# A change to a kernel

A Trainium2 kernel in raw Bass. Each change is traced through the code before it is run; then its result is given, and at the end why.

## The inputs

From the reference program:

~~~python
D_MODEL = 1024
BATCH = 1
SEQ = 256
DEPTH = 2
CHUNK = 64
MIX_WIDTH = D_MODEL
RWKV_HEADS = 8
RWKV_HEAD_DIM = 64
RWKV_WIDTH = RWKV_HEADS * RWKV_HEAD_DIM
DECAY_LORA = 64
ICL_LORA = 64
GATE_LORA = 128
RWKV_IN = 3 * RWKV_WIDTH + DECAY_LORA + ICL_LORA + GATE_LORA
RET_HEADS = 4
RET_QK_DIM = 64
RET_V_DIM = 128
RET_QK_WIDTH = RET_HEADS * RET_QK_DIM
RET_V_WIDTH = RET_HEADS * RET_V_DIM
RET_IN = 2 * RET_QK_WIDTH + 2 * RET_V_WIDTH
PROJ_WIDTH = RWKV_IN + RET_IN
D_FF = 2816
ROPE_BASE = 10000.0
NORM_EPS = 1e-6
LN_X_EPS = 64e-5
HEAD_DIM = 64
A_Q_HEADS = 8
A_KV_HEADS = 2
A_GROUP = A_Q_HEADS // A_KV_HEADS
WINDOW = 128
BLOCK = 128
ROPE_THETA = 500000.0
ROPE_DIM = HEAD_DIM // 4
A_WIDTH = A_Q_HEADS * HEAD_DIM
KV_WIDTH = A_KV_HEADS * HEAD_DIM
B_GROUPS = 8
B_GROUP_DIM = 64
B_WIDTH = B_GROUPS * B_GROUP_DIM
CHUNK_2 = 128
EVEN_IN_WIDTH = A_WIDTH + 2 * KV_WIDTH + 2 * B_WIDTH
EVEN_MIX_WIDTH = A_WIDTH + B_WIDTH
POOL_WINDOWS = (2, 4, 8, 16)
MEM_LEN = 256
def setup_inputs(seed=0):
    out = dict(first_inputs(seed))
    for name, value in second_inputs(seed + 1).items():
        if name != "x":
            out[name + "_2"] = value
    return out
def setup_inputs(seed=0):
    import zlib
    import numpy as np
    out = dict(_drawn_inputs(seed))
    spreads = {}
    factors = {'ln_x_b': 2.745,
     'l0_sinks_2': 8.0,
     'l0_sgu_ln_g_2': 2.97,
     'l0_sgu_ln_b_2': 8.0,
     'l1_ln3_b_2': 2.861}
    for name, (base, spread) in spreads.items():
        noise = np.random.default_rng([zlib.crc32(name.encode()), seed]).standard_normal(out[name].shape)
        drawn = base * np.exp(spread * noise) if base else spread * noise
        out[name] = __import__('jax').numpy.asarray(drawn.astype(out[name].dtype))
    for name, factor in factors.items():
        out[name] = (out[name] * factor).astype(out[name].dtype)
    return out
~~~

## The kernel

This version passes the check below. Parts that the changes do not touch are left out, as marked.

~~~python
from contextlib import ExitStack
import numpy as np
import concourse.bass as bass
from concourse import mybir
F32 = mybir.dt.float32
F32R = mybir.dt.float32r
BF16 = mybir.dt.bfloat16
I32 = mybir.dt.int32
ALU = mybir.AluOpType
ACT = mybir.ActivationFunctionType
AX = mybir.AxisListType
ds = bass.ds
P = 128
D = 1024
S = 256
NT = S // P
KB = D // P
DEPTH = 2
FF = 2816
# ... lines 20 to 32 left out
STEPS_FFN = FF // P
TURNS_FFN = STEPS_FFN // 2
T_IDENT, T_CUMI, T_CUMX, T_TOT, T_LMASK, T_LEV, T_ROT, T_DIST = 0, 128, 256, 384, 392, 904, 1672, 1800
# ... lines 36 to 46 left out
W0 = 448
# ... lines 48 to 51 left out
NE = 16
# ... lines 53 to 67 left out
PAIR_CHUNKS = 12
PC = PAIR_CHUNKS * NP
NSLOT = 3
UNIT_BANKS = (0, 1, 2, 3, 5, 6)
# ... lines 72 to 109 left out
    to = np.arange(S)[None, :]
# ... lines 111 to 120 left out
    r[:, R_ID:R_ID + NE] = np.arange(NE)
    r[:, R_RANK:R_RANK + NE * NE] = np.arange(NE * NE) // NE
    return t.astype(np.float32)
VEC_LAYER = 63
RSQ = 7
# ... lines 126 to 132 stand in the diff
NORMS = 3 * DEPTH + 1
MASKS = ((0, 0), (1, 0), (0, 1), (1, 1)) + tuple((lev, hf) for lev in range(2, 6) for hf in range(2))
SHIFTS = 5
LAST_TURN = 20
def both_blocks(nc, A, out):
    ctx = ExitStack()
    with ctx:
        def sb(name, shape, dt=F32):
            return ctx.enter_context(nc.sbuf_tensor(name, shape, dt))
        def sem(name):
            return ctx.enter_context(nc.semaphore(name))
        PS = ctx.enter_context(nc.psum_tensor("PS", [P, 8, 512], F32))
        tab = sb("tab", [P, T_RES])
        x = sb("x", [P, NT, D])
        xn_at = nc.sbuf_base
        xn = sb("xn", [P, NT, D])
# ... lines 149 to 154 stand in the diff
        gain = sb("gain", [P, 2, D])
        raw = sb("raw", [P, 3, 2, 1024])
        whi = sb("whi", [P, 3, 1024], F32R)
        wlo = sb("wlo", [P, 3, 1024], F32R)
        gs = sb("gs", [P, 2, S])
        h32 = sb("h32", [P, 2, S])
        hTh = sb("hTh", [P, 2, S], F32R)
        hTl = sb("hTl", [P, 2, S], F32R)
        rws = sb("rws", [P, KB, 2, NE], F32R)
        zero = sb("zero", [P, 512], BF16)
        rs_in = sb("rs_in", [P, 16])
        rs_out = sb("rs_out", [P, 16])
        neg_half = sb("neg_half", [P, 16])
        spare16 = sb("spare16", [P, 16])
        root = sb("root", [P, NT])
        gainT = sb("gainT", [P, 3 * KB])
        gainT_all = sb("gainT_all", [P, NORMS * KB])
        bonus = sb("bonus", [P, 16])
        decC = sb("decC", [P, 16])
        proj_at = nc.sbuf_base
        proj = sb("proj", [P, NT, PROJ])
        par = sb("par", [P, 5, RW])
        RA_at = nc.sbuf_base
        RA = sb("RA", [P, 5376])
        RB_at = nc.sbuf_base
        RB = sb("RB", [P, 5888])
        gt = sb("gt", [P, NT, RW])
        tl_at = nc.sbuf_base
        tl = sb("tl", [P, 4, NT, RW])
        at = nc.alloc_sbuf_tensor_at
        memh = at("memh", [P, KB, S], F32R, offset=proj_at)
        meml = at("meml", [P, KB, S], F32R, offset=proj_at + 4 * KB * S)
        xrh = at("xrh", [P, NT, D], F32R, offset=xn_at)
        xrl = at("xrl", [P, NT, D], F32R, offset=tl_at)
        pick = at("pick", [P, NT, SLOTS], F32R, offset=gain_at)
        pickT = at("pickT", [P, NB, S], F32R, offset=RA_at + 4 * 2048)
        xgh = at("xgh", [P, KB, LARGE], F32R, offset=proj_at)
        xgl = at("xgl", [P, KB, LARGE], F32R, offset=RB_at)
        pairs_at = (proj_at + 4 * KB * LARGE, RB_at + 4 * KB * LARGE)
        xgp = [at(f"xgp{n}", [P, KB, 2 * P], F32, offset=pairs_at[n]) for n in range(2)]
# ... lines 195 to 211 left out
        ident = tab[:, T_IDENT:T_IDENT + P]
# ... lines 213 to 221 left out
        root_row = RB[:, 3072:3328]
        scaled = RB[:, 3328:4352].rearrange("p (j n) -> p j n", j=2)
# ... lines 224 to 277 left out
        iota, before, ones = (rt_tab[:, c0:c0 + P] for c0 in (R_IOTA, R_BEFORE, R_ONE))
# ... lines 279 to 313 left out
        xT_dve = sem("xT_dve")
        rw_split = sem("rw_split")
        mem_split = sem("mem_split")
        raw_in = [[sem(f"{m}_in{n}") for n in range(2)] for m in ("gate", "up", "down")]
        hi_done = [sem(f"{m}_hi") for m in ("gate", "up", "down")]
        lo_done = [sem(f"{m}_lo") for m in ("gate", "up", "down")]
        used = [sem(f"{m}_used") for m in ("gate", "up", "down")]
# ... lines 321 to 324 left out
        root_spread = sem("root_spread")
        gu_scaled = sem("gu_scaled")
        silu_ready = sem("silu_ready")
        h_ready = sem("h_ready")
        hT_ready = sem("hT_ready")
# ... lines 330 to 332 left out
        chunk_used = sem("chunk_used")
# ... lines 334 to 450 left out
        def hold(eng, signal, value):
            eng.wait_ge(signal, value)
            eng.sem_inc(paces[eng.engine], 1)
        def chain(eng, signal, start):
            def step(ins):
                step.n += 1
                ins.then_inc(signal, 1)
                eng.wait_ge(signal, start + step.n)
# ... lines 459 to 464 left out
        def _(sp):
            sp.dma_start(ident, A["tables"][:, T_IDENT:T_IDENT + P]).then_inc(start_in, 16)
# ... lines 467 to 545 left out
            for l in range(DEPTH):
# ... lines 547 to 601 left out
                def pair_load(c):
                    p, part, slot = c // PAIR_CHUNKS, c % PAIR_CHUNKS, c % NSLOT
# ... lines 604 to 610 left out
                    for e in range(2):
                        dst = ring[2 * slot + e][:]
                        if part < 8:
                            sp.dma_start(dst.rearrange("p (k f) -> p k f", k=2), half_of("e_up" if part < 4 else "e_gate", at_p[e], part % 4)).then_inc(p_in[slot], 16)
                        else:
                            sp.dma_start(dst, rows_of(at_p[e], part - 8)).then_inc(p_in[slot], 16)
# ... lines 617 to 666 left out
        def _(pool):
# ... lines 668 to 671 left out
            with pool.Fori(0, DEPTH) as l:
# ... lines 673 to 676 left out
                for t in range(NT):
                    for lev, hf in MASKS:
# ... lines 679 to 686 left out
                        nc.gpsimd.tensor_tensor(Aoff[lev % 2][:, hs], Lm[:, hs, 0:P], mask.unsqueeze(1).to_broadcast([P, 4, P]),
                                                ALU.mult).then_inc(aoff_ready, 1)
                    rsqrt(RSQ * l + 3 + t, 0, RH)
                rsqrt(RSQ * l + 5, RH, 2 * RH)
                rsqrt(RSQ * l + 6, 0, NT, root)
            rsqrt(RSQ * DEPTH, 0, NT, root)
            rsqrt(RSQ * DEPTH + 1, 0, 16)
            with pool.Fori(0, 3 * DEPTH) as k:
                for t in range(NT):
                    rsqrt(RSQ * DEPTH + 2 + 2 * k + t, t, t + 1)
        @block.scalar
        def _(act):
# ... lines 699 to 702 left out
            def turn_split(r):
                for b in range(4):
                    act.wait_ge(xT_psum, 4 * r + b + 1)
                    nc.scalar.activation(xTh[:, 2 * b:2 * b + 2, :].rearrange("p k s -> p (k s)"), PS[:, 4 + b, :], ACT.Copy).then_inc(xT_act, 1)
            def turn_scaled(r, gains, banks=range(4), at=4):
                for b in banks:
                    act.wait_ge(xT_psum, 4 * r + b + 1)
                    for i in range(2):
                        k = 2 * b + i
                        last = nc.scalar.activation(xTh[:, k, :], PS[:, at + b, i * S:(i + 1) * S], ACT.Copy, scale=gains[:, k:k + 1])
# ... lines 713 to 715 left out
                    nc.scalar.activation(xn[:, t], x[:, t], ACT.Square, scale=1.0 / 32, accum_out=rs_in[:, t:t + 1]).then_inc(sq_done, 1)
            def split(m, turn, j, slot=None, past=0):
                act.wait_ge(raw_in[m][j], 16 * (turn + past) + 16)
                if slot is None:
                    act.wait_ge(used[m], 2 * turn + j + 1)
# ... lines 721 to 748 stand in the diff
                n = 0
                def split_e():
                    nonlocal n
                    act.wait_ge(e_raw_in(n), 16 * (t_end + NC // NRAW * l + n // NRAW + 1))
                    if n < 3:
                        act.wait_ge(used[n], 2 * t_end + 1)
                    elif n < NW:
# ... lines 756 to 760 left out
                def silu_e(i):
                    act.wait_ge(e_used, NC * l + gate_end(i))
                    nc.scalar.activation(gsf[0:CAPS[i]], PS[0:CAPS[i], GB, :], ACT.Silu).then_inc(e_silu, 1)
# ... lines 764 to 774 left out
                for p in range(NP):
                    for s in range(3):
# ... lines 777 to 780 left out
                        if s == 2:
                            act.wait_ge(p_used, PC * l + PAIR_CHUNKS * p + 8)
                            nc.scalar.activation(gsp, PS[:, 7, :], ACT.Silu).then_inc(e_silu, 1)
                        if u + 1 < STEPS_D:
                            split(0, turn + j, 1 - j, past=past)
# ... lines 786 to 794 left out
                        act.wait_ge(used[1], 2 * turn + j + 1 + 1)
                        nc.scalar.activation(gs[:, j], PS[:, 4 + j, 0:S], ACT.Silu).then_inc(silu_ready, 1)
# ... lines 797 to 838 left out
            with act.Fori(0, DEPTH) as l:
# ... lines 840 to 845 left out
                def split_mix(q, width):
                    act.wait_ge(chunk_in[q % 4], 16 * (10 * l + q // 4) + 16)
                    if q == 0:
                        act.wait_ge(used[2], 2 * (t0 + TURNS_FFN))
                    if q == 2:
                        act.wait_ge(used[2], 2 * (t0 + TURNS_FFN) + 1)
                    if q > 2:
                        act.wait_ge(chunk_used, 40 * l + q + 2)
                    nc.scalar.activation(whi[:, MIX_SLOT[q % 3], 0:2 * width], raw[:, q % 4 // 2, q % 2, 0:2 * width], ACT.Copy).then_inc(chunk_hi, 1)
                def turn_out(part):
                    for i in (2 * part, 2 * part + 1):
                        b = TURN_OUT[i]
                        act.wait_ge(xT_psum, 4 * (4 * l + 2) + i + 1)
                        nc.scalar.activation(xTh[:, 2 * b:2 * b + 2, :].rearrange("p k s -> p (k s)"), PS[:, 4 + b, :], ACT.Copy).then_inc(xT_act, 1)
                def evac_in(n):
                    act.wait_ge(group_done, 10 * l + n + 1 + CR)
                    if n == 0:
                        act.wait_ge(rs_given, RSQ * l + 2)
# ... lines 864 to 867 left out
                def shift_rows(n):
                    cols = shift_cols(n)
                    act.wait_ge(group_out, 10 * l + n + 1 + CR)
# ... lines 871 to 912 left out
                act.wait_ge(group_out, 10 * l + 8 + CR)
                nc.scalar.activation(proj[:, :, GCOL:PROJ], proj[:, :, GCOL:PROJ], ACT.Silu).then_inc(ret_g, 1)
# ... lines 915 to 921 left out
                for t in range(NT):
# ... lines 923 to 938 left out
                    for hf in range(2):
                        rows = slice(64 * hf, 64 * hf + 64)
# ... lines 941 to 946 left out
                    act.wait_ge(y_psum, 2 * l + t + 1)
                    nc.scalar.activation(xn[:, t, 0:RW], PS[:, 1, :], ACT.Copy).then_inc(y_ready, 1)
                for q in range(35, 38):
                    split_mix(q, 512)
                turn_out(1)
# ... lines 952 to 958 stand in the diff
                ffn(t0 + TURNS_FFN)
                nc.scalar.activation(gainT[:], gainT_all[:, 3 * KB:6 * KB], ACT.Copy).then_inc(gain_turned, 1)
            def gains(k, g, b):
                act.wait_ge(norm_done, k + 1)
                act.dma_start(gain[:, 0], g.partition_broadcast(P)).then_inc(gain_in[0], 16)
                act.dma_start(gain[:, 1], b.partition_broadcast(P)).then_inc(gain_in[1], 16)
            def evac(n, dst, rooted=False):
                act.wait_ge(group_done, n + 1 + CR)
                b = 2 * (n % 2)
                if rooted:
                    for t in range(NT):
                        last = nc.scalar.activation(dst[:, t], PS[:, b + t, 0:dst.shape[2]], ACT.Copy, scale=root[:, t:t + 1])
# ... lines 971 to 974 left out
            def evac_turned(n, dst, j):
                act.wait_ge(group_done, n + 1 + CR)
                b = 2 * (n % 2)
                nc.scalar.activation(dst[:, 4 * j:4 * j + 4, :].rearrange("p k s -> p (k s)"), PS[:, b:b + 2, :].rearrange("p b n -> p (b n)"),
                                     ACT.Copy).then_inc(group_out, 1)
            q = 40 * DEPTH
            def split_chunks(count, width=512):
                nonlocal q
# ... lines 983 to 991 stand in the diff
                if l:
                    gains(3 * l, A[f"l{l}_ln1_g_2"], A[f"l{l}_ln1_b_2"])
                n = 20 + 14 * l
                r = 10 if l == 0 else 15
                if l == 0:
                    for j in range(4):
                        split_chunks(4 if j < 3 else 2, W0)
                        if j == 0:
                            act.wait_ge(rs_given, RSQ * DEPTH + 1)
                        evac(n + j, hid[:, :, j * W0:(j + 1) * W0], True)
# ... lines 1002 to 1009 left out
                    act.wait_ge(group_out, n + CR)
                    nc.scalar.activation(hid[:, :, 768:1792], hid[:, :, 768:1792], ACT.Gelu_apprx_tanh).then_inc(hid_act, 1)
                else:
                    n += 4
                    for j in range(2):
                        split_chunks(4 if j == 0 else 2)
# ... lines 1016 to 1104 left out
        def _(dve):
            nc.vector.memset(zero[:], 0.0).then_inc(setup, 1)
# ... lines 1107 to 1109 left out
            dve.sem_inc(hT_ready, CR)
            for m in range(3):
                dve.sem_inc(lo_done[m], CR)
            dve.sem_inc(chunk_lo, 4)
# ... lines 1114 to 1118 left out
            def turn_scaled(r, gains, banks=range(4), at=4):
                for b in banks:
                    dve.wait_ge(xT_act, 4 * r + b + 1)
                    for i in range(2):
                        k = 2 * b + i
                        last = nc.vector.scalar_tensor_tensor(out=xTl[:, k, :], in0=PS[:, at + b, i * S:(i + 1) * S], scalar=gains[:, k:k + 1],
                                                              in1=xTh[:, k, :].bitcast(F32), op0=ALU.mult, op1=ALU.subtract)
                    last.then_inc(xT_dve, 1)
            def turn_rows(r, dst):
                dve.sem_inc(xn_ready, 2)
                for b in (1, 3):
                    dve.wait_ge(xT_psum, 4 * r + b + 1)
                    nc.vector.tensor_copy(dst[:, 2 * b:2 * b + 2, :].rearrange("p k s -> p (k s)"), PS[:, 4 + b, :]).then_inc(xT_dve, 2)
            def turn_split(r, between=None):
                for b in range(4):
# ... lines 1134 to 1136 left out
                    f = slice(2 * b, 2 * b + 2)
                    nc.vector.tensor_tensor(xTl[:, f, :].rearrange("p k s -> p (k s)"), PS[:, 4 + b, :],
                                            xTh[:, f, :].rearrange("p k s -> p (k s)").bitcast(F32), ALU.subtract).then_inc(xT_dve, 1)
            def split_chunk(ns, c, width):
                dve.wait_ge(chunk_hi, 4 * ns + c + 1)
                nc.vector.tensor_tensor(wlo[:, SPLIT_AT[c], 0:2 * width], raw[:, c // 2, c % 2, 0:2 * width],
                                        whi[:, SPLIT_AT[c], 0:2 * width].bitcast(F32), ALU.subtract).then_inc(chunk_lo, 1)
            def split(m, turn, j, slot=None):
# ... lines 1145 to 1169 stand in the diff
                        ffn_step(t0 + g, j)
                ffn_step(t0 + TURNS_FFN - 1, 0)
                ffn_step(t0 + TURNS_FFN - 1, 1, False)
                dve.wait_ge(tile_done, n + 1)
                for t in range(NT):
                    if t:
                        dve.wait_ge(used[2], 2 * (t0 + TURNS_FFN) + 1)
                    nc.vector.scalar_tensor_tensor(out=x[:, t], in0=acc[:, t * D:(t + 1) * D], scalar=0.5, in1=x[:, t], op0=ALU.mult, op1=ALU.add)\
                        .then_inc(xn_ready, 1)
            def heads(ap):
                return ap.rearrange("p t (h n) -> p t h n", h=RH)
            def per_head(ap):
                return ap.rearrange("p (t h) -> p t h", t=NT).unsqueeze(3).to_broadcast([P, NT, RH, RN])
            def row(ap):
                return ap.unsqueeze(1).to_broadcast([P, NT, ap.shape[1]])
            dve.wait_ge(start_in, 16 * (2 + NORMS))
            dve.sem_inc(xn_ready, NT)
            TTop = nc.vector.tensor_tensor
            with dve.Fori(0, DEPTH) as l:
                own = chain(dve, vec, l * VEC_LAYER)
                t0 = 2 * TURNS_FFN * l
                split(0, t0, 0)
                turn_scaled(4 * l, gainT[:, 0:KB])
                split(1, t0, 0)
                ask_root(3 * l)
                ffn(own, t0, 2 * l)
                def split_mix(q, width):
                    dve.wait_ge(chunk_hi, 40 * l + q + 1)
                    w = MIX_SLOT[q % 3]
                    nc.vector.tensor_tensor(wlo[:, w, 0:2 * width], raw[:, q % 4 // 2, q % 2, 0:2 * width],
                                            whi[:, w, 0:2 * width].bitcast(F32), ALU.subtract).then_inc(chunk_lo, 1)
# ... lines 1201 to 1221 left out
                for n in range(1, 8):
# ... lines 1223 to 1233 left out
                    if n == 2:
                        dve.sem_inc(shifted, 1)
# ... lines 1236 to 1240 left out
                    if n == 6:
# ... lines 1242 to 1248 left out
                        dve.wait_ge(group_out, 10 * l + 6 + CR)
# ... lines 1250 to 1263 left out
                def turn_out(part):
                    for i in (2 * part, 2 * part + 1):
                        f = slice(2 * TURN_OUT[i], 2 * TURN_OUT[i] + 2)
                        dve.wait_ge(xT_act, 4 * (4 * l + 2) + i + 1)
                        TTop(xTl[:, f, :].rearrange("p k s -> p (k s)"), PS[:, 4 + TURN_OUT[i], :],
                             xTh[:, f, :].rearrange("p k s -> p (k s)").bitcast(F32), ALU.subtract).then_inc(xT_dve, 1)
# ... lines 1270 to 1338 left out
                for t in range(NT):
# ... lines 1340 to 1379 left out
                    else:
                        head_scale(0)
                        dve.sem_inc(xn_ready, 1)
                    for hf in range(2):
# ... lines 1384 to 1395 left out
                        dve.sem_inc(z_state, 1)
# ... lines 1397 to 1404 left out
                dve.sem_inc(xn_ready, 1)
                turn_out(1)
                for j in range(2):
# ... lines 1408 to 1412 left out
                    dve.wait_ge(group_done, 10 * l + 8 + j + 1 + CR)
                    xs = x[:, :, j * 512:(j + 1) * 512]
                    TTop(xs, xs, PS[:, OUT_BANK[j]:OUT_BANK[j] + 2, :], ALU.add).then_inc(group_out, 1)
                    dve.wait_ge(group_out, 10 * l + 8 + j + 1 + CR)
                    dve.sem_inc(xn_ready, 1)
# ... lines 1418 to 1425 left out
            def layer_norm(k, r):
# ... lines 1427 to 1434 left out
                dve.sem_inc(norm_done, 1)
            q = 40 * DEPTH
            def split_chunks(count, width=512):
                nonlocal q
                for _ in range(count):
                    split_chunk(q // 4, q % 4, width)
                    q += 1
            def turn_for_group(r, width=512, turned=True):
                if turned:
                    dve.sem_inc(xn_ready, 2)
                split_chunks(1, width)
                turn_split(r, lambda: split_chunks(1, width))
            def residual(n, k):
# ... lines 1448 to 1452 left out
                dve.wait_ge(group_done, n + 1 + CR)
                xs = x[:, :, 0:512]
                nc.vector.scalar_tensor_tensor(out=xs, in0=xs, scalar=ALPHA, in1=PS[:, 0:2, :], op0=ALU.mult, op1=ALU.add).then_inc(group_out, 1)
                dve.wait_ge(group_out, n + 1 + CR)
# ... lines 1457 to 1460 left out
                for t in range(NT):
                    if t == 0:
                        dve.wait_ge(tile_done, 2 * DEPTH + k + 1)
                    else:
                        dve.wait_ge(group_done, n + 2 + CR)
# ... lines 1466 to 1469 left out
                dve.sem_inc(group_out, 1)
# ... lines 1471 to 1474 left out
            def window_attention():
# ... lines 1476 to 1506 left out
                dve.wait_ge(group_out, 24 + CR)
# ... lines 1508 to 1566 left out
            def memory_attention(l):
                def ask(h):
# ... lines 1569 to 1595 left out
            def experts(l):
# ... lines 1597 to 1608 left out
                dve.sem_inc(re_asked, 1)
# ... lines 1610 to 1673 left out
                for m in range(2):
                    split(m, t0, 0)
# ... lines 1676 to 1696 left out
                    dve.wait_ge(eo_hi, NB * l + NP + i + 1)
                    hi, lo, b0 = out_of(i)
                    TTop(lo[0:R], PS[0:R, b0:b0 + 2, :].rearrange("p b n -> p (b n)"), hi[0:R].bitcast(F32), ALU.subtract).then_inc(eo_lo, 1)
                def pair_out(p):
                    dve.wait_ge(eo_hi, NB * l + p + 1)
# ... lines 1702 to 1710 stand in the diff
                    TTop(hTl[:, j], h32[:, j], hTh[:, j].bitcast(F32), ALU.subtract).then_inc(hT_ready, 1)
                dve.wait_ge(wrow_ready, l + 1)
                for p in range(NP):
                    for s in range(3):
                        u = 3 * p + s
# ... lines 1716 to 1722 left out
                        if u + 1 < STEPS_D:
                            split(0, turn + j, 1 - j)
                            split(1, turn + j, 1 - j)
# ... lines 1726 to 1729 left out
                        split(2, turn, j)
# ... lines 1731 to 1770 left out
            for l in range(DEPTH):
# ... lines 1772 to 1778 left out
                else:
# ... lines 1780 to 1783 left out
                    for j in range(2):
                        turn_scaled(16, pscale, range(2 * j, 2 * j + 2), 0)
                        dve.wait_ge(xT_dve, 4 * 16 + 2 * j + 2)
                        dve.sem_inc(group_out, 1)
                    dve.sem_inc(xn_ready, 2)
# ... lines 1789 to 1807 left out
        def _(pe):
            mm = nc.tensor.matmul
            pe.wait_ge(setup, 3)
            for m in range(3):
                pe.sem_inc(used[m], 1)
            pe.sem_inc(chunk_used, 4)
            pe.sem_inc(group_done, CR)
            pe.sem_inc(group_out, CR)
            def keep_busy(rounds, bank=7):
                with pe.Fori(0, rounds):
                    for _ in range(8):
                        mm(PS[:, bank, :], zero[:, 0:P], zero[:], start=True, stop=True)
            def warm(count, bank=5):
                for _ in range(count):
                    mm(PS[:, bank, :], zero[:, 0:P], zero[:], start=True, stop=True)
            def turn_x(r, halves=False):
                for part in range(2):
                    pe.wait_ge(xn_ready, 2 * r + part + 1)
                    for k in range(4 * part, 4 * part + 4) if halves else range(KB):
                        for t in range(NT) if halves else (part,):
                            last = nc.tensor.transpose(PS[:, 4 + k // 2, (2 * (k % 2) + t) * P:(2 * (k % 2) + t + 1) * P], x[:, t, k * P:(k + 1) * P], ident)
# ... lines 1829 to 1832 left out
            def turn_rows(r, src=xn, wait=True):
                pe.wait_ge(xn_ready, 2 * r + 2)
                for b in range(4):
                    for n in range(4):
                        last = nc.tensor.transpose(PS[:, 4 + b, n * P:(n + 1) * P], src[:, n % 2, (2 * b + n // 2) * P:(2 * b + n // 2 + 1) * P], ident)
                    last.then_inc(xT_psum, 1)
                if wait:
                    turned(r)
# ... lines 1841 to 1863 stand in the diff
                    ts = slice(t * P, (t + 1) * P)
                    for n in range(2):
                        out_, ns = PS[:, 2 * t + n, :], slice(n * 512, (n + 1) * 512)
                        mm(out_, hTh[:, j, ts], whi[:, slot, ns], start=opens, stop=False, skip_group_check=True)
                        mm(out_, hTh[:, j, ts], wlo[:, slot, ns], start=False, stop=False, skip_group_check=True)
                        last = mm(out_, hTl[:, j, ts], whi[:, slot, ns], start=False, stop=False, skip_group_check=True)
                    if ends and t == 0:
                        last.then_inc(tile_done, 1)
                last.then_inc(used[2], 1)
# ... lines 1873 to 1887 stand in the diff
                down(t0 + TURNS_FFN - 1, 1, ends=True)
            def count(l):
                pe.wait_ge(routed, 8 * l + 2)
                for t in range(NT):
                    last = mm(PS[:, UB, 0:NE], ones, sel[:, t * NE:(t + 1) * NE], start=(t == 0), stop=(t == 1))
# ... lines 1893 to 1898 left out
            def gather(l):
                for part, end in enumerate(PICKED):
                    pe.wait_ge(routed, 8 * l + 5 + part)
                    for b in range(PICKED[part - 1] if part else 0, end):
                        for t in range(NT):
                            c0 = b % 2 * S + t * P
                            last = nc.tensor.transpose(PS[0:ROWS[b], TURN_BANKS[b // 2], c0:c0 + P],
                                                       pick[:, t, BLOCK_AT[b]:BLOCK_AT[b + 1]].bitcast(F32), ident)
                        if b % 2 or b == NB - 1:
                            last.then_inc(pickT_psum, 1)
                for e in range(ND):
                    for t in range(NT):
                        c0 = e * S + t * P
                        row = PS[:, 7, c0:c0 + P] if e < 2 else PS[:, 6, t * P:(t + 1) * P]
                        last = mm(row, wr[:, t * NE + e:t * NE + e + 1].to_broadcast([P, P]), ident, start=True, stop=True)
                last.then_inc(rt_psum, 1)
                mm(PS[:, UB, 64:64 + NE], zero[:, 0:P], zero[:, 0:NE], start=True, stop=False, skip_group_check=True)
                for i in range(NL):
                    for t in range(NT):
                        c = t * NE + ND + i
                        mm(PS[0:CAPS[i], UB, 64 + ND + i:65 + ND + i], pick[:, t, SLOT_AT[i]:SLOT_AT[i + 1]].bitcast(F32), wr[:, c:c + 1],
                           start=False, stop=False, skip_group_check=True)
                for p in range(NP):
                    for t in range(NT):
                        for e in range(2):
                            c, c0 = t * NE + ND + NL + 2 * p + e, LARGE + P * p + HALF * e
                            last = mm(PS[HALF * e:HALF * e + HALF, UB, 64 + ND + NL + p:65 + ND + NL + p], pick[:, t, c0:c0 + HALF].bitcast(F32), wr[:, c:c + 1],
                                      start=False, stop=False, skip_group_check=True)
                last.then_inc(rt_psum, 1)
                pe.wait_ge(xr_split, 2 * l + 2)
                for u in range(UNITS):
                    ks, bank = slice(u // 4 * P, (u // 4 + 1) * P), UNIT_BANKS[u % 6]
# ... lines 1931 to 1951 left out
            def experts(l):
# ... lines 1953 to 2005 left out
                def pair_chunk(p, c):
                    at_c = PAIR_CHUNKS * p + c
                    slot = at_c % NSLOT
                    pe.wait_ge(p_in[slot], 32 * (PC // NSLOT * l + at_c // NSLOT + 1))
# ... lines 2010 to 2013 left out
                    for k in range(2):
                        for e in range(2):
                            rows, cs = slice(HALF * e, HALF * e + HALF), slice(k * 512, (k + 1) * 512)
                            if c < 8:
                                kk_, c0 = 2 * (c % 4) + k, P * (p % 2) + HALF * e
                                last = mm(PS[rows, 6 + c // 4, :], xgp[p // 2][:, kk_, c0:c0 + HALF], ring[2 * slot + e][:, cs], start=(kk_ == 0), stop=(kk_ == KB - 1),
                                          skip_group_check=True)
# ... lines 2021 to 2056 left out
                pe.wait_ge(hT_ready, 2 * t_end + 1)
                up_or_gate(0, UB, 0, 2)
                down(t_end - 1, 1)
                for i in range(NL + 1):
                    if i < NL:
# ... lines 2062 to 2066 left out
                        else:
                            pair_scatter(NP - 1)
                            pe.wait_ge(hT_ready, 2 * t_end + 2)
# ... lines 2070 to 2079 left out
            def group_end(n4):
                pe.wait_ge(chunk_used, 4 * n4 + 4 + 4)
                pe.sem_inc(group_done, 1)
            def group(n, n4, ns, slot, width, at=SPLIT_AT, of=(xTh, xTl), r=None, tiles=False):
                pe.wait_ge(group_out, n + 1)
                for c in range(4):
                    pe.wait_ge(chunk_lo, 4 * ns + c + 1 + 4)
                    if r is not None:
                        pe.wait_ge(xT_dve, 4 * r + c + 1)
                    for t in range(NT):
                        if tiles and c == 3 and t:
                            last.then_inc(tile_done, 1)
                        for i in range(2):
                            out_, k, ts, ws = PS[:, 2 * slot + t, 0:width], 2 * c + i, slice(t * P, (t + 1) * P), slice(i * width, (i + 1) * width)
                            mm(out_, of[0][:, k, ts], whi[:, at[c], ws], start=(k == 0), stop=False)
                            mm(out_, of[0][:, k, ts], wlo[:, at[c], ws], start=False, stop=False)
                            last = mm(out_, of[1][:, k, ts], whi[:, at[c], ws], start=False, stop=(k == KB - 1))
                    last.then_inc(chunk_used, 1)
                group_end(n4)
            def mix_at(n):
                return tuple(MIX_SLOT[(4 * n + c) % 3] for c in range(4))
            keep_busy(2)
            pe.wait_ge(start_in, 16 * (2 + NORMS))
            nc.tensor.transpose(PS[:, 3, 0:NORMS * KB], gain_rows, ident[0:NORMS * KB, 0:NORMS * KB]).then_inc(gain_psum, 1)
# ... lines 2104 to 2110 stand in the diff
                    group(10 * l + n, 10 * l + n, 10 * l + n, n % 2, GW, mix_at(n), r=4 * l + 1 if n == 0 else None)
                    if n == 3:
                        pe.wait_ge(lora_act, 2 * l + 2)
                        pe.wait_ge(shifted, l + 1)
                        for b in range(2):
                            for t in range(NT):
                                last = nc.tensor.transpose(PS[:, 4, (2 * b + t) * P:(2 * b + t + 1) * P], proj[:, t, 1536 + b * P:1536 + (b + 1) * P], ident)
                        last.then_inc(lT_psum, 1)
                    if n == 4:
                        pe.wait_ge(lT_ready, l + 1)
                        pe.wait_ge(param_in, 176 * l + 176)
                        for t in range(NT):
                            ts = slice(t * P, (t + 1) * P)
# ... lines 2124 to 2154 left out
                pe.wait_ge(group_out, 10 * l + 8 + CR)
# ... lines 2156 to 2198 left out
                for t in range(NT):
# ... lines 2200 to 2254 left out
                    for hf in range(2):
# ... lines 2256 to 2282 left out
                        for q in range(4):
                            qs = slice(q * P, (q + 1) * P)
# ... lines 2285 to 2287 left out
                    for h in range(RH):
                        b, q = 64 * (h % 2), h // 2
                        hs = slice(h * RN, (h + 1) * RN)
                        mm(PS[:, 1, hs], Lm[:, h, 128:256], U[:, hs], start=(h == 0), stop=False, skip_group_check=True)
                        mm(PS[:, 1, hs], Lm[:, h, 384:512], v[h], start=False, stop=False, skip_group_check=True)
                    for q in range(4):
                        for hf in range(2):
                            ch = 2 * t + hf
                            if ch:
                                last = mm(PS[64 * hf:64 * hf + 64, 1, q * P:(q + 1) * P], ARTs[t][:, q, P + 64 * hf:P + 64 * hf + 64],
                                          Zs[:, ch - 1, q, :], start=False, stop=False, skip_group_check=True)
                    last.then_inc(y_psum, 1)
                for i, (j, c) in enumerate(OUT_CHUNKS):
# ... lines 2301 to 2304 left out
                    pe.wait_ge(xT_dve, 4 * (4 * l + 2) + TURN_OUT.index(c) + 1)
                    w = MIX_SLOT[(32 + i) % 3]
                    for t in range(NT):
                        for k in (2 * c, 2 * c + 1):
                            out_, ts, ws = PS[:, OUT_BANK[j] + t, :], slice(t * P, (t + 1) * P), slice((k % 2) * 512, (k % 2 + 1) * 512)
                            mm(out_, xTh[:, k, ts], whi[:, w, ws], start=(k == 4), stop=False)
                            mm(out_, xTh[:, k, ts], wlo[:, w, ws], start=False, stop=False)
                            last = mm(out_, xTl[:, k, ts], whi[:, w, ws], start=False, stop=(k == 3))
                    last.then_inc(chunk_used, 1)
                    if i == 5 or i == 7:
# ... lines 2315 to 2321 stand in the diff
                nonlocal n4, ns
                group(n, n4, ns, n % 2, width, of=of, r=r, tiles=tiles)
                n4, ns = n4 + 1, ns + 1
            def memory_values(n):
                nonlocal n4
                slot = n % 2
                pe.wait_ge(group_out, n + 1)
                for c in range(4):
                    pe.wait_ge(chunk_in[c], 16 * n4 + 16)
                    w = chunk_raw(c, 2, 512)
                    for t in range(NT):
                        for i in range(2):
                            last = mm(PS[:, 2 * slot + t, :], memT[:, 2 * c + i, t * P:(t + 1) * P], w[:, i, :],
                                      start=(c == 0 and i == 0), stop=(c == 3 and i == 1))
                    last.then_inc(chunk_used, 1)
                group_end(n4)
                n4 += 1
            def group_turned(n, split, of=(xTh, xTl), r=None):
                nonlocal n4, ns
                slot = n % 2
                pe.wait_ge(group_out, n + 1)
                for c in range(4):
                    if r is not None:
                        pe.wait_ge(xT_dve, 4 * r + c + 1)
                    if split:
# ... lines 2347 to 2350 left out
                    for f in range(4):
                        out_ = PS[:, 2 * slot + f // 2, (f % 2) * S:(f % 2 + 1) * S]
                        for i in range(2):
                            k, ws = 2 * c + i, slice(i * 512 + f * P, i * 512 + (f + 1) * P)
                            opens, closes = k == 0 and f % 2 == 0, k == KB - 1
                            if split:
                                mm(out_, whi[:, SPLIT_AT[c], ws], of[0][:, k, :], start=opens, stop=False, skip_group_check=True)
                                mm(out_, whi[:, SPLIT_AT[c], ws], of[1][:, k, :], start=False, stop=False, skip_group_check=True)
                                last = mm(out_, wlo[:, SPLIT_AT[c], ws], of[0][:, k, :], start=False, stop=closes, skip_group_check=True)
                            else:
                                last = mm(out_, w[:, i, f * P:(f + 1) * P], memT[:, k, :], start=opens, stop=closes, skip_group_check=True)
                    last.then_inc(chunk_used, 1)
# ... lines 2363 to 2367 left out
            for l in range(DEPTH):
# ... lines 2369 to 2375 left out
                if l == 0:
# ... lines 2377 to 2411 left out
                    pe.wait_ge(group_out, n + CR)
# ... lines 2413 to 2419 left out
                    for h in range(QH):
                        ks = slice(640 + 64 * (h // 4), 704 + 64 * (h // 4))
# ... lines 2422 to 2428 left out
                else:
                    pe.wait_ge(pool_in, 32)
                    pe.wait_ge(group_out, n + CR)
# ... lines 2432 to 2438 left out
                    for j in range(2):
                        pe.wait_ge(group_out, n + 1)
                        for g in range(2):
# ... lines 2442 to 2448 left out
                            last.then_inc(chunk_used, 1)
                        pe.wait_ge(chunk_used, 4 * n4 + 2 * j + 2 + 4)
                        pe.sem_inc(group_done, 1)
                        pe.sem_inc(xT_psum, 2)
# ... lines 2453 to 2463 left out
                for h in range(XH):
                    pe.wait_ge(group_out, n - 1 + h // 2 + CR)
# ... lines 2466 to 2488 left out
                for k in range(KB):
                    out_, both = PS[0:2 * NE, 0, 0:S], rws[:, k].rearrange("p c e -> p (c e)")
                    if k % 2 == 0:
                        pe.wait_ge(xT_dve, 4 * (r + 2) + k // 2 + 1)
# ... lines 2493 to 2499 left out
                if l == 0:
# ... lines 2501 to 2507 left out
                    pe.wait_ge(group_out, 38 + CR)
# ... lines 2509 to 2540 left out
~~~

## The check

Each version is built for the chip and then run in the instruction-level simulator with its race detector on. The run must end, and the outputs must be finite and agree with the reference within bounds. A version can fail by a data race, a semaphore race, a deadlock, NaN or inf, wrong values, a read of memory that it has not written, or a refusal by the build. The simulator fills memory that was never written with NaN and refuses most reads of bytes that still belong to an earlier tile.

## Change 1, to the kernel above

~~~diff
--- before.py
+++ after.py
@@ -126,7 +126,7 @@
 SPLIT_AT = (0, 1, 2, 1)
 CR = 2
 ORDER = (3, 4, 1, 2, 0, 5, 6, 7)
-MIX_SLOT = (2, 0, 1)
+MIX_SLOT = (2, 1, 0)
 OUT_CHUNKS = ((0, 2), (0, 3), (1, 2), (1, 3), (0, 0), (0, 1), (1, 0), (1, 1))
 OUT_BANK = (2, 6)
 TURN_OUT = (2, 3, 0, 1)
@@ -149,6 +149,7 @@
         xT_at = nc.sbuf_base
         xTh = sb("xTh", [P, KB, S], F32R)
         xTl = sb("xTl", [P, KB, S], F32R)
+        xT2 = nc.alloc_sbuf_tensor_at("xT2", [P, 2, KB, S], F32R, offset=xT_at)
         solve_a = nc.alloc_sbuf_tensor_at("solve_a", [P, KB * S], F32, offset=xT_at)
         solve_b = nc.alloc_sbuf_tensor_at("solve_b", [P, KB * S], F32, offset=xT_at + 4 * KB * S)
         gain_at = nc.sbuf_base
@@ -721,28 +722,34 @@
                 nc.scalar.activation(whi[:, m if slot is None else slot], raw[:, m, j], ACT.Copy).then_inc(hi_done[m], 1)
             def first_split(turn, past=0):
                 for m in range(2):
-                    if m == 1:
+                    if m == 0:
                         act.wait_ge(used[2], 2 * turn + 1)
                     split(m, turn, 0, past=past)
             def split_chunk(n4, c, width):
                 act.wait_ge(chunk_in[c], 16 * n4 + 16)
                 act.wait_ge(chunk_used, 4 * n4 + c + (3 if c % 2 else 1))
                 nc.scalar.activation(whi[:, SPLIT_AT[c], 0:2 * width], raw[:, c // 2, c % 2, 0:2 * width], ACT.Copy).then_inc(chunk_hi, 1)
-            def step(turn, j, more=True, ffn=False):
+            def step(turn, j, more=True):
+                gate, up = (PS[:, 4 + 2 * j + m, S:2 * S] for m in range(2))
+                act.wait_ge(used[0], 2 * turn + j + 1 + 1)
+                nc.scalar.activation(scaled[:, j, 0:S], gate, ACT.Copy).then_inc(silu_ready, 1)
                 if more:
-                    for m in range(2):
-                        split(m, turn + j, 1 - j)
+                    split(0, turn + j, 1 - j)
+                else:
+                    split(2, turn, j, 0)
+                act.wait_ge(gu_scaled, 8 * turn + 4 * j + 2)
+                nc.scalar.activation(gs[:, j], scaled[:, j, 0:S], ACT.Silu).then_inc(silu_ready, 1)
                 act.wait_ge(used[1], 2 * turn + j + 1 + 1)
-                if ffn:
-                    act.wait_ge(gu_scaled, 2 * turn + j + 1)
-                nc.scalar.activation(gs[:, j], scaled[:, j, 0:S] if ffn else PS[:, 4 + j, 0:S], ACT.Silu).then_inc(silu_ready, 1)
-                split(2, turn, j, 1 if ffn and not more else None)
+                nc.scalar.activation(scaled[:, j, S:2 * S], up, ACT.Copy).then_inc(silu_ready, 1)
+                if more:
+                    split(1, turn + j, 1 - j)
+                    split(2, turn, j)
             def ffn(t0):
                 with act.Fori(0, TURNS_FFN - 1) as g:
                     for j in range(2):
-                        step(t0 + g, j, ffn=True)
-                step(t0 + TURNS_FFN - 1, 0, ffn=True)
-                step(t0 + TURNS_FFN - 1, 1, False, ffn=True)
+                        step(t0 + g, j)
+                step(t0 + TURNS_FFN - 1, 0)
+                step(t0 + TURNS_FFN - 1, 1, False)
             def experts(l):
                 t0 = 4 * TURNS_FFN + ND * TURNS_E * l
                 t_end = t0 + ND * TURNS_E
@@ -952,7 +959,7 @@
                 for q in range(38, 40):
                     split_mix(q, 512)
                 for m in range(2):
-                    act.wait_ge(chunk_used, 40 * l + 38 + m + 4)
+                    act.wait_ge(chunk_used, 40 * l + 39 + 4)
                     split(m, t0 + TURNS_FFN, 0)
                 turn_scaled(4 * l + 3, gainT[:, 2 * KB:3 * KB])
                 squares()
@@ -983,9 +990,8 @@
                 for _ in range(count):
                     split_chunk(q // 4, q % 4, width)
                     q += 1
-            split_chunks(1, W0)
             act.wait_ge(used[2], 8 * TURNS_FFN + 1)
-            split_chunks(1, W0)
+            split_chunks(2, W0)
             turn_scaled(8, gainT_all[:, 6 * KB:7 * KB])
             squares()
             for l in range(DEPTH):
@@ -1145,25 +1151,38 @@
                 w = m if slot is None else slot
                 dve.wait_ge(hi_done[m], 2 * turn + j + 1)
                 nc.vector.tensor_tensor(wlo[:, w], raw[:, m, j], whi[:, w].bitcast(F32), ALU.subtract).then_inc(lo_done[m], 1)
-            def ffn_step(turn, j, more=True, ahead=False):
-                if more and not ahead:
-                    for m in range(2):
-                        split(m, turn + j, 1 - j)
-                dve.wait_ge(used[1], 2 * turn + j + 2)
-                nc.vector.tensor_tensor(scaled[:, j].rearrange("p (m s) -> p m s", m=2), PS[:, 4 + j, :].rearrange("p (m s) -> p m s", m=2),
-                                        root_row.unsqueeze(1).to_broadcast([P, 2, S]), ALU.mult).then_inc(gu_scaled, 1)
-                dve.wait_ge(silu_ready, 2 * turn + j + 1)
-                nc.vector.tensor_tensor(h32[:, j], gs[:, j], scaled[:, j, S:2 * S], ALU.mult)
-                nc.vector.tensor_tensor(hTh[:, j], gs[:, j], scaled[:, j, S:2 * S], ALU.mult).then_inc(h_ready, 1)
+            def ffn_step(turn, j, more=True, rooted=None):
+                gate, up = (PS[:, 4 + 2 * j + m, 0:S] for m in range(2))
+                g, u = (scaled[:, j, m * S:(m + 1) * S] for m in range(2))
+                dve.wait_ge(silu_ready, 6 * turn + 3 * j + 1)
+                nc.vector.tensor_tensor(g, gate, g, ALU.add).then_inc(gu_scaled, 1)
+                if rooted:
+                    split(0, turn + j, 1 - j)
+                    rooted()
+                dve.wait_ge(gu_scaled, 8 * turn + 4 * j + 1)
+                nc.vector.tensor_tensor(g, g, root_row, ALU.mult).then_inc(gu_scaled, 1)
+                if more and not rooted:
+                    split(0, turn + j, 1 - j)
+                elif not more:
+                    split(2, turn, j, 0)
+                dve.wait_ge(silu_ready, 6 * turn + 3 * j + 2)
+                nc.vector.tensor_tensor(gs[:, j], gs[:, j], root_row, ALU.mult).then_inc(gu_scaled, 1)
+                dve.wait_ge(silu_ready, 6 * turn + 3 * j + 3)
+                nc.vector.tensor_tensor(u, up, u, ALU.add).then_inc(gu_scaled, 1)
+                dve.wait_ge(gu_scaled, 8 * turn + 4 * j + 4)
+                nc.vector.tensor_tensor(h32[:, j], gs[:, j], u, ALU.mult)
+                nc.vector.tensor_tensor(hTh[:, j], gs[:, j], u, ALU.mult).then_inc(h_ready, 1)
                 dve.wait_ge(h_ready, 2 * turn + j + 1)
                 nc.vector.tensor_tensor(hTl[:, j], h32[:, j], hTh[:, j].bitcast(F32), ALU.subtract).then_inc(hT_ready, 1)
-                split(2, turn, j, None if more else 1)
+                if more:
+                    split(1, turn + j, 1 - j)
+                    split(2, turn, j)
             def ffn(own, t0, n):
-                for m in range(2):
-                    split(m, t0, 1)
-                dve.wait_ge(root_spread, n + 1)
-                own(nc.vector.tensor_copy(root_row, PS[:, 6, 0:S]))
-                ffn_step(t0, 0, ahead=True)
+                def root_copied():
+                    dve.wait_ge(root_spread, 2 * n + 1)
+                    own(nc.vector.tensor_copy(root_row, PS[:, 3, 0:S]))
+                    dve.sem_inc(root_spread, 1)
+                ffn_step(t0, 0, rooted=root_copied)
                 ffn_step(t0, 1)
                 with dve.Fori(1, TURNS_FFN - 1) as g:
                     for j in range(2):
@@ -1702,9 +1721,9 @@
                     TTop(pol[:], PS[:, 6:8, :].rearrange("p b n -> p (b n)"), poh[:].bitcast(F32), ALU.subtract).then_inc(eo_lo, 1)
                 def dense_hidden(u):
                     n_, j = 2 * t0 + u, u % 2
-                    dve.wait_ge(silu_ready, n_ + 1)
+                    dve.wait_ge(silu_ready, 8 * STEPS_FFN + n_ + 1)
                     TTop(uw[:], PS[:, 4 + j, S:2 * S], wrow[:, u // (2 * TURNS_E)], ALU.mult).then_inc(gu_scaled, 1)
-                    dve.wait_ge(gu_scaled, n_ + 1)
+                    dve.wait_ge(gu_scaled, 12 * STEPS_FFN + n_ + 1)
                     TTop(h32[:, j], gs[:, j], uw[:], ALU.mult)
                     TTop(hTh[:, j], gs[:, j], uw[:], ALU.mult).then_inc(h_ready, 1)
                     dve.wait_ge(h_ready, n_ + 1)
@@ -1841,23 +1860,33 @@
             def turned(r):
                 pe.wait_ge(xT_act, 4 * r + 4)
                 hold(pe, xT_dve, 4 * r + 4)
-            def gate_up_half(turn, j, m, r=None):
+            def gate_up_half(turn, j, m):
                 pe.wait_ge(lo_done[m], 2 * turn + j + 1 + CR)
                 if m == 0:
                     pe.wait_ge(hT_ready, 2 * turn + j + 1)
                 for k in range(KB):
-                    if r is not None and m == 0 and k % 2 == 0:
-                        pe.wait_ge(xT_dve, 4 * r + k // 2 + 1)
                     out_, ks = PS[:, 4 + j, m * S:(m + 1) * S], slice(k * P, (k + 1) * P)
                     mm(out_, whi[:, m, ks], xTh[:, k, :], start=(k == 0), stop=False)
                     mm(out_, whi[:, m, ks], xTl[:, k, :], start=False, stop=False)
                     last = mm(out_, wlo[:, m, ks], xTh[:, k, :], start=False, stop=(k == KB - 1))
                 last.then_inc(used[m], 1)
-            def gate_up(turn, j, r=None):
+            def gate_or_up(turn, j, m, r=None):
+                pe.wait_ge(lo_done[m], 2 * turn + j + 1 + CR)
+                if m == 0:
+                    pe.wait_ge(hT_ready, 2 * turn + j + 1)
+                both, first = PS[:, 4 + 2 * j + m, :], PS[:, 4 + 2 * j + m, 0:S]
+                for k in range(KB):
+                    if r is not None and m == 0 and k % 2 == 0:
+                        pe.wait_ge(xT_dve, 4 * r + k // 2 + 1)
+                    ks = slice(k * P, (k + 1) * P)
+                    mm(both, whi[:, m, ks], xT2[:, :, k, :], start=(k == 0), stop=False, skip_group_check=True)
+                    last = mm(first, wlo[:, m, ks], xTh[:, k, :], start=False, stop=(k == KB - 1), skip_group_check=True)
+                last.then_inc(used[m], 1)
+            def gate_up(turn, j):
                 for m in range(2):
-                    gate_up_half(turn, j, m, r)
+                    gate_or_up(turn, j, m)
             def down(turn, j, opens=False, ends=False):
-                slot = 1 if ends else 2
+                slot = 0 if ends else 2
                 pe.wait_ge(lo_done[2], 2 * turn + j + 1 + CR)
                 pe.wait_ge(hT_ready, 2 * turn + j + 1 + CR)
                 for t in range(NT):
@@ -1873,15 +1902,21 @@
             def step(turn, j):
                 gate_up(turn + j, 1 - j)
                 down(turn, j)
-            def ffn(t0, r, ask):
-                for b in range(4):
+            def ffn(t0, r, ask, nth):
+                for b in range(3):
                     mm(PS[:, b, :], zero[:, 0:P], zero[:], start=True, stop=False, skip_group_check=True)
-                gate_up(t0, 0, r)
+                gate_or_up(t0, 0, 0, r)
                 pe.wait_ge(rs_given, ask + 1)
                 for t in range(NT):
-                    last = mm(PS[:, 6, t * P:(t + 1) * P], root[:, t:t + 1].to_broadcast([P, P]), ident, start=True, stop=True)
+                    last = mm(PS[:, 3, t * P:(t + 1) * P], root[:, t:t + 1].to_broadcast([P, P]), ident, start=True, stop=True)
                 last.then_inc(root_spread, 1)
-                with pe.Fori(0, TURNS_FFN - 1) as g:
+                gate_or_up(t0, 0, 1)
+                gate_up(t0, 1)
+                pe.wait_ge(root_spread, 2 * nth + 2)
+                mm(PS[:, 3, :], zero[:, 0:P], zero[:], start=True, stop=False, skip_group_check=True)
+                down(t0, 0)
+                step(t0, 1)
+                with pe.Fori(1, TURNS_FFN - 1) as g:
                     for j in range(2):
                         step(t0 + g, j)
                 step(t0 + TURNS_FFN - 1, 0)
@@ -2104,7 +2139,7 @@
             with pe.Fori(0, DEPTH) as l:
                 turn_x(4 * l)
                 pe.wait_ge(gain_turned, l + 1)
-                ffn(2 * TURNS_FFN * l, 4 * l, RSQ * l)
+                ffn(2 * TURNS_FFN * l, 4 * l, RSQ * l, 2 * l)
                 turn_x(4 * l + 1)
                 warm(3, 0)
                 for n in range(8):
@@ -2315,7 +2350,7 @@
                         pe.wait_ge(chunk_used, 40 * l + 32 + i + 1 + 4)
                         pe.sem_inc(group_done, 1)
                 turn_x(4 * l + 3, True)
-                ffn(2 * TURNS_FFN * l + TURNS_FFN, 4 * l + 3, RSQ * l + 6)
+                ffn(2 * TURNS_FFN * l + TURNS_FFN, 4 * l + 3, RSQ * l + 6, 2 * l + 1)
             n4 = 10 * DEPTH
             ns = 10 * DEPTH
             def group2(n, width, of=(xTh, xTl), r=None, tiles=False):
~~~

### Trace

1. Hunks in order.
 - `MIX_SLOT` becomes (2, 1, 0): the whi/wlo slots of the mix chunks.
 - `xT2` [P,2,KB,S] F32R at `xT_at`, over xTh and xTl.
 - ACT `first_split`, `step`, `ffn`: `used`, `silu_ready` (3 per step), `gu_scaled`, scaled, gs.
 - ACT `split_mix` tail, then the q = 80 chunk splits: waits on `chunk_used` and `used[2]`.
 - DVE `ffn_step`, `ffn`: `gu_scaled` (4 per step), `root_spread`, root_row from PS bank 3.
 - DVE `dense_hidden`: offsets 8 and 12 times STEPS_FFN.
 - PE `gate_or_up`, `down`, `ffn`: banks 4 to 7 and 3, last slot 0, argument `nth`.

2. Does `xT2` fit? KB*S*4 = 8192 bytes per tensor. `xTh` and `xTl` are adjacent from `xT_at`, just as `solve_b` at `xT_at + 4 * KB * S` assumes. `xT2[:, :, k, :]` is [P,2,256]: 512 columns, with xTh first and xTl second. The output `PS[:, 4+2j+m, :]` is 512 fp32, one bank. The moving maximum is 512. Legal, with no space added.

3. Arithmetic of `gate_or_up`. The first mm gives whi·xTh in columns 0:S and whi·xTl in S:2S. The second adds wlo·xTh to 0:S. At k=0 start covers the bank, and the second mm accumulates. At k=7 the first mm has stop=False, so the S:2S half never receives a stop, though `skip_group_check=True` is set. The Trainium skill, PSUM page, says last_mm has no observable effect. Gate is the sum of the halves, which DVE forms as `gate + g`. Correct.

4. Banks. j=0 uses 4 and 5; j=1 uses 6 and 7. `down` uses 0 to 3. The root row moved from bank 6 to bank 3. PE opens only banks 0 to 2 with zero matmuls, spreads root into 3, waits `root_spread` >= 2*nth+2, then zeroes bank 3 with start=True. Each ffn adds 1 by PE and 1 by DVE: n-th wait on DVE 2n+1, on PE 2n+2. DVE's `n` is `2 * l` for the first ffn, and PE's nth is 2l and 2l+1. DVE's inc follows `own(...)`, which waits for the copy through `chain`. Ordered.

5. Does the turned x in banks 4 to 7 get overwritten too soon? `turn_x` writes PS 4..7. ACT and DVE `turn_scaled` read bank 4+b. The first `gate_or_up(t0,0,0,r)` waits `xT_dve` >= 4r+k//2+1 for each k, so k=0 starts writing bank 4 after b=0 is read. Bank 5 is written by `gate_or_up(t0,0,1)` after all four waits. DVE's b read waits on `xT_act` for b, and its last read increments `xT_dve`, so both readers are done. Bank 4 at k=0 is safe, and banks 6, 7 come later. Closed.

6. PE order with `lo_done` and `used`. PE's used[0] at (turn, j) is 2turn+j+2 with the initial 1. ACT step waits `used[0] >= 2*turn+j+1+1`. Good. ACT reads the gate lo half of bank 4+2j, and DVE reads the hi half after `silu_ready` 6turn+3j+1, which ACT's copy raised. So ACT's gate copy and DVE's gate read of that bank are ordered.
 - Up: ACT copies up after `used[1]`, raises the third silu, and DVE waits 6turn+3j+3. Ordered.
 - Does PE write bank 4+2j meanwhile? Its next write there is two steps later, `gate_or_up(turn+1, j, 0)`, which waits `hT_ready >= 2(turn+1)+j+1`. With the initial CR=2 that is real count 2turn+j+1, meaning step (turn,j) finished. Good for m=1 as well, since m=0 is earlier on PE.

7. ACT writes of whi. `split(m, turn, j)` waits `used[m] >= 2*turn+j+1`, with initial 1, so use count 2turn+j. `split(0, turn+j, 1-j)`: for j=0, (turn,1), used[0] >= 2turn+2, already met. For j=1, (turn+1,0), used >= 2turn+3: gate (turn,1) done. The raw loads are per half j. DVE's lo of slot m must precede ACT's rewrite of whi: PE's use waits lo_done, so used[m] covers it. DVE rewriting wlo waits `hi_done`, which followed used. Closed.

8. Deadlock hunt, steady step (T,j). ACT: gate copy, split0 next, wait gu_scaled 8T+4j+2, silu, wait used[1], up copy, split1 next, split2.
 - DVE: silu+1, add, wait +1, mult, split0 (hi_done by ACT's split0, issued earlier), wait silu+2, mult (+3), wait silu+3, add (+4), h, split1, split2.
 - gu_scaled per step is g add, g mult, gs mult, u add = 4. ACT's wait +2 is after the mult. DVE's wait +4 covers all four.
 - For PE, `step(turn,j)` is gate_up of the next step and then down(turn,j). gate_up(next,0) needs lo_done[0] of next: ACT's split0 after the gate copy of this step. It needs hT_ready 2next+1, i.e. the step before this one. gate_up(next,1) needs split1 of next, after ACT's up copy of this step. That needs used[1] of this step. No cycle. down needs split2 and hT of this step, with used[2] from the previous down: `used[2] >= 2turn+j+1` means 2T+j downs done. PE issues the previous down before this gate_up. Fine.

9. First trip. DVE before ffn: `split(0,t0,0)`, turn_scaled, `split(1,t0,0)`, ask_root. PE issues gate (t0,0,0), waits rs_given, spreads root, then up (t0,0,1), then gate_up(t0,1). ACT step(t0,0): gate copy, split0(t0,1), wait gu+2. DVE: g add, split(0,t0,1), rooted waits root_spread 1, copies, increments, mults; silu; up. PE gate_up(t0,1) needs lo[0](t0,1), done before root; lo[1](t0,1) comes after hT of (t0,0), which needs used[1](t0,0). Satisfied. Gate(t0,1) waits hT_ready >= 2t0+2; initial CR gives 2t0+2. Good. PE then waits root_spread, zeroes bank 3 and runs down(t0,0). `step(t0,1)` is gate_up(t0+1,0), down(t0,1). The loops on PE and DVE run 1..TURNS_FFN-2, matching ACT's 0..TURNS_FFN-2 with the first trip included. Zeroing bank 3 before `down` is ordered on PE.
 With `rooted`, more=True: `if more and not rooted` is false and `elif not more` is false. split0 occurs once. Good.

10. Was bank 3 free at the spread? Before the first ffn, bank 3 holds the gain transpose, read before gain_turned; PE waits `gain_turned` >= l+1. For the second ffn, OUT_BANK[0]=2 gives banks 2, 3 and [1]=6 gives 6, 7, and DVE adds them into x before xn_ready, on which turn_x(4l+3) waits. For l=1, the previous ffn's accumulators are read before xn_ready too. The former code already zeroed bank 3 at the same point. Closed.

11. Last step: `down(..., 1, ends=True)` uses slot 0; ACT `split(2, turn, 1, 0)` without `more` waits `used[2]` only. Is whi slot 0 free? It follows `used[0] >= 2turn+3`, the final gate (turn,1). DVE wlo[0] follows hi_done[2]. Both issue it early, while up (slot 1) runs. Slot 2's previous down is untouched. Since ACT waits used[2] >= 2turn+2 (down(turn,0) done), and PE's down(turn,0) comes after gate_up(turn,1) in `step(t0+TURNS_FFN-1,0)`, it needs split2 of (turn,0), issued earlier by ACT. DVE must then process split2(turn,0) earlier: yes, the end of the prior step. PE's down(turn,0) needs hT(turn,0): done. No cycle.

12. Slots after the ffn. MIX_SLOT (2,1,0): q=0 → 2, q=1 → 1, q=2 → 0. In `split_mix`, q=0 waits used[2] >= 2(t0+TURNS) = all downs but the last: slot 2 free (last down is in slot 0). q=1 has no wait: slot 1 last used by up (turn,1), issued before down(turn,0) on PE, whose completion q=0's wait covers; matmuls complete in program order. q=2 waits for the last down: slot 0. This matches. For q>2, `chunk_used >= 40l+q+2` with initial 4 means q-2 chunks used, that is, chunk q-3, same slot. Good.
 DVE `split_mix` writes wlo after chunk_hi, ordered likewise.
 PE `mix_at(n)` uses the same tuple, and `w = MIX_SLOT[(32+i)%3]`.

13. Mix end. q=37 %3=1 → slot 1; q=38 → 2 → slot 0; q=39 → 0 → slot 2. Then `split(0)` writes slot 0, last used by q=38: requires 39 chunks used, 40l+39+4. The new wait is exactly that. Slot 1, q=37: covered. Slot 2 (q=39): split(2,...) in the first `step`, after used[0] of the first gate, which PE issues after chunk 39. Closed; the raw buffer waits are with the loads, not shown and unchanged.
 But raw half timing: the loader (SP) waits for raw reuse in lines left out, presumably on lo_done, whose totals per m are unchanged.

14. q = 80 chunks: SPLIT_AT (0,1,2,1). Formerly slot 0 was free before the last down in slot 1; now slot 0 holds the last down, so both wait on used[2] >= 8*TURNS_FFN+1. Four ffns of 2*TURNS each give 8*TURNS plus initial 1. Right. ACT has raised everything PE needs by then. `first_split` for experts: slot 0 at m=0 now waits used[2] >= 2turn+1; total downs 2turn, so complete. If the downs preceding the experts are all issued, true. The expert's own first split follows groups, as before. But `down(t_end - 1, 1)` in experts uses ends=False, slot 2, and so does ACT expert `split` code. `ends` is used only in ffn.
 `first_split` is called in ffn context too? ACT before the loop and after ffn (lines 840 to 845 left out) probably calls it for t0. For l=1, ffn 2's last down is in slot 0, so m=0 must wait: matched.

15. DVE's `split(0, t0, 0)` at the top of the loop follows hi_done. For l=1 ACT's first split waits for used[2] 2t0+1. PE's last down requires hT, already issued by DVE. Fine.

16. ACT step's WAR items. scaled[:, j] written by ACT at (T,j): last read by DVE u at (T-1,j), hTh/h32. ACT waits used[0] of (T,j), for which PE waited hT_ready of (T-1,j). hTl's wait chain includes h_ready; h32's read of gs and u precedes hTh on DVE's in-order queue, and hTl followed h_ready. Covered transitively. gs[:, j] is rewritten after that too. ACT reads scaled g for silu after gu+2; ACT's u half is distinct.
 DVE `gs*root` writes gs at +3, then hTh reads it after waiting +4. Good. The first-trip DVE mult with root_row: root copied via `own`, waited on. Was root_row/scaled (RB 3072:4352) free? For the first ffn, formerly DVE wrote it after used[1]; now ACT writes scaled at the first gate. In the second ffn, RB readers are the mix stages on PE, DVE, ACT and possibly Pool, all before turn_x(4l+3) or y_ready. PE ran out-projection on data dependent on DVE's xn; PE's own reads precede used[0]. DVE's precede xT_dve, which PE awaited. Pool's `Aoff` work is consumed before y. For l=1's first ffn, readers are the prior ffn. Closed as far as printed.

17. `silu_ready` at the experts: dense used one silu per step before, wait n_+1 with n_ = 2t0+u and t0 counting 4*TURNS_FFN. FFN steps = 4*STEPS_FFN (STEPS=22, TURNS=11): 88 steps. Silu now 3*88 = 264; formerly 88; difference 176 = 8*22. Matches `8 * STEPS_FFN`. gu_scaled: 4*88 = 352 against 88: 264 = 12*22. Matches. In ffn, `6*turn+3*j`: turn from 0 to 43, contiguous. `8*turn+4*j`: same. The `used[1]` counts are unchanged.
 Dense `hT_ready` writes: its gs producer `act.wait_ge(used[1]...)` unchanged, reading PS 4+j columns; `gate_up_half` retained.

18. Semaphore race on `root_spread`: PE inc to 2n+1, DVE waits 2n+1; DVE inc to 2n+2, PE waits 2n+2 before the next spread. Ordered. `gu_scaled` is raised by DVE alone, and `silu_ready` by ACT alone. The +1 and +2 waits are separated in order; ACT waits +2 while the DVE mult waits for +1 first. u add after gs mult without a wait for that mult; ordinary.

19. PSUM conflicts in bank 4+2j: ACT copies up from bank 5+2j after its wait for `gu_scaled` 8T+4j+2, when DVE's read of bank 4+2j is done. ACT copies the gate of step (T,j+1) from bank 6 while DVE reads up of bank 5. Distinct. PE writes another bank. Root copy in bank 3: PE meanwhile writes banks 5, 6, 7. DVE's root copy waits root_spread. Good.
 In the mix, `warm(3,0)` and group n=0 write banks 0.., ordered as before by r waits. After ffn 1, turn_x(4l+1) writes banks 4 to 7: last reads of up bank 7 by DVE precede x's xn_ready. ACT's precede silu_ready. Closed.
 After ffn, DVE reads acc t=0 after `tile_done` while PE writes t=1 in banks 2, 3. Bank 3 is correctly in that half.

20. Operands: DVE `tensor_tensor(g, gate, g)` has one PSUM input. gs × root_row are SBUF. The alternate `nc.vector` write over its own input is exact in place. Numerics: silu is taken on gate*root, gs then multiplied by root, u unrooted: silu(g·r)·r·u is right. root_row is along tokens S, as in the old broadcast. ACT's last slot-0 split reads raw[:, 2, 1], right.

21. Weighing. No fault stands in the printed lines. The riskiest access is the early last-down split into slot 0, closed by `act.wait_ge(used[0], 2 * turn + j + 1 + 1)`, with its follow-on in `q == 2` closed by `act.wait_ge(used[2], 2 * (t0 + TURNS_FFN) + 1)`. The residual risk lies in left-out lines such as the loader waits and the other users of slots. The forecast is a pass.

Verdict before the run: it passes the check (chance of passing: 82 in 100).

### Result

The version read memory that it had not written, or went out of bounds.

~~~text
RuntimeError: Attempt to read data for sbuf tensor xT2_49 (id: 11) accessed memory that's potentially conflicting with
  - xTh (line 141, 
~~~

## Trying a fix

The message, cut after its first conflicting entry, refuses a read through `xT2` because bytes it covers belong to `xTh`. The added line places `xT2` over both tensors at `xT_at`, but nothing printed writes through it. ACT `turn_scaled` writes `xTh[:, k, :]` and DVE writes `xTl[:, k, :]`; PE `gate_or_up` then reads `xT2[:, :, k, :]`, first in the opening `ffn`. The wait on `xT_dve` orders the accesses, yet the reader is a different tensor from the one that owns the bytes. Step 2 checked only addresses and size. A repair has to give writer and reader one tensor while keeping the 512-column operand. Making `xTh` and `xTl` views of `xT2` at their declaration does that for every user. No other name the change adds is a second tensor over written bytes.

~~~diff
--- before.py
+++ after.py
@@ -148,7 +148,6 @@
         xn = sb("xn", [P, NT, D])
         xT_at = nc.sbuf_base
-        xTh = sb("xTh", [P, KB, S], F32R)
-        xTl = sb("xTl", [P, KB, S], F32R)
-        xT2 = nc.alloc_sbuf_tensor_at("xT2", [P, 2, KB, S], F32R, offset=xT_at)
+        xT2 = sb("xT2", [P, 2, KB, S], F32R)
+        xTh, xTl = xT2[:, 0], xT2[:, 1]
         solve_a = nc.alloc_sbuf_tensor_at("solve_a", [P, KB * S], F32, offset=xT_at)
         solve_b = nc.alloc_sbuf_tensor_at("solve_b", [P, KB * S], F32, offset=xT_at + 4 * KB * S)
~~~

Writes through the views and the wide read now name the same tensor, at the same addresses: 2 * 8192 bytes per partition, so the space total and `solve_a`, `solve_b` stay put. Indexing a view again has a precedent in `scaled[:, j, 0:S]`. The risks are a left-out use that needs a tensor rather than a view, ownership tracked coarser than bytes against `solve_a` and `solve_b`, and a later fault that this early refusal hid. A pass is more likely. Chance of passing: 76 in 100.

The patched version passed the check.

The run confirms that one allocation with two views is accepted, left-out uses of the names included; the patched version was not run on a chip. The wide matmul reads the same addresses after the same waits, so the patch only quiets the check while the program does the same as before. It gives up no overlap and no part of the change. `solve_a` and `solve_b` caused no refusal in this run.

## Why change 1 failed

The check's own rule decides: the simulator refuses most reads of bytes that still belong to an earlier tile, and it refused this one, however well it is ordered. Before the change, `gate_up_half` read the halves under the names that had written them, so the rule was met. By the printed code a chip would read the right bytes either way; this was not run.

The trace in hindsight. Step 2 went wrong. It asked "Does `xT2` fit?" and answered "Legal" from adjacency, size and the limits on the bank and the moving operand, leaning on `solve_b` at `xT_at + 4 * KB * S`. That allocation proves the address, not that one tensor may read what another wrote. Searching the diff for a write to `xT2` finds none, only the moving operand in `gate_or_up`. Step 3 then checked the sums without asking whose bytes they were, and step 21 ranked a different access as riskiest. Its sentence "No fault stands in the printed lines" is false: the new allocation and the read through it are both in the diff.

Step 11 also misreads the last split. It says that `split(2, turn, 1, 0)` "waits `used[2]` only", and later that "ACT waits used[2] >= 2turn+2". With slot 0 passed, `if slot is None:` skips that wait. Slot 0 is protected by the earlier `act.wait_ge(used[0], 2 * turn + j + 1 + 1)`, which at j = 1 asks for 2·turn + 3, so the last gate has finished. The conclusion that slot 0 is free stands on that wait alone.

To carry over. When a change adds an overlapping SBUF allocation and moves a read onto its name, check that the bytes were written through that same allocation; matching offset, size and semaphore order do not satisfy this simulator.
